# A change to a kernel

A Trainium2 kernel in raw Bass. Each change is traced through the code before it is run; then its result is given, and at the end why.

## The inputs

From the reference program:

~~~python
D_MODEL = 1024
BATCH = 1
SEQ = 128
DEPTH = 2
DEC_BATCH = 1
DEC_SEQ = 512
PAST_LEN = 128
GRID_W = 64
N_MIXERS = 2
N_ATTN_LAYERS = (DEPTH + N_MIXERS - 1) // N_MIXERS
N_SSD_LAYERS = DEPTH // N_MIXERS
N_HEADS = 16
N_KV_HEADS = 4
HEAD_DIM = D_MODEL // N_HEADS
KV_REP = N_HEADS // N_KV_HEADS
ROPE_THETA = 10000.0
Q_BLOCK = 128
SSD_EXPAND = 2
D_INNER = SSD_EXPAND * D_MODEL
SSD_HEAD_DIM = 64
SSD_HEADS = D_INNER // SSD_HEAD_DIM
SSD_GROUPS = 4
SSD_REP = SSD_HEADS // SSD_GROUPS
D_STATE = 128
D_CONV = 5
CHUNK = 128
CONV_DIM = D_INNER + 2 * SSD_GROUPS * D_STATE
IN_PROJ_DIM = D_INNER + CONV_DIM + 2 * SSD_HEADS
N_EXPERTS = 16
N_EXPERT_GROUPS = 4
EXPERTS_PER_GROUP = N_EXPERTS // N_EXPERT_GROUPS
TOP_K = 2
D_FF_EXPERT = D_MODEL // 4
EPS = 1e-6
kernel_name = "hybrid_gqa_ssd_moe_diffusion_step"
F32 = jnp.float32
~~~

The reference program's inputs, by name, type and shape:

~~~text
x_prompt: float32 [1, 128, 1024]
x_sample: float32 [1, 512, 1024]
c: float32 [1, 1024]
c_ctx: float32 [1024]
cache_k: float32 [1, 1, 128, 4, 64]
cache_v: float32 [1, 1, 128, 4, 64]
state_ssm: float32 [1, 1, 2, 32, 64, 128]
mod_w: float32 [2, 1024, 6144]
mod_b: float32 [2, 6144]
norm1_g: float32 [2, 1024]
norm2_g: float32 [2, 1024]
attn_w_qkv: float32 [1, 1024, 1536]
attn_q_norm_g: float32 [1, 64]
attn_k_norm_g: float32 [1, 64]
attn_w_o: float32 [1, 1024, 1024]
ssd_in_proj: float32 [1, 1024, 5184]
ssd_conv_w: float32 [1, 5, 3072]
ssd_conv_b: float32 [1, 3072]
ssd_dt_bias: float32 [1, 2, 32]
ssd_a_log: float32 [1, 2, 32]
ssd_d: float32 [1, 32]
ssd_norm_g: float32 [1, 2048]
ssd_out_proj: float32 [1, 2048, 1024]
router_w: float32 [1024, 16]
router_b: float32 [16]
expert_w_gate: float32 [2, 16, 1024, 256]
expert_w_up: float32 [2, 16, 1024, 256]
expert_w_down: float32 [2, 16, 256, 1024]
~~~

## The kernel

This version passes the check below. Parts that the changes do not touch are left out, as marked.

~~~python
import math
import numpy as np
import concourse.bass as bass
from concourse import mybir
from contextlib import ExitStack
F32 = mybir.dt.float32
I32 = mybir.dt.int32
U32 = mybir.dt.uint32
ALU = mybir.AluOpType
ACT = mybir.ActivationFunctionType
AX = mybir.AxisListType
P = 128
D = 1024
KD = D // P
SEQ, DEC = 128, 512
TOK = SEQ + DEC
NT = TOK // P
PAST = 128
GRID_W = 64
NH, NKV, HD = 16, 4, 64
QK = (NH + NKV) * HD
DI = 2048
SH, SG, SP, SN = 32, 4, 64, 128
# ... lines 24 to 29 left out
PG = 1024
T_ID, T_UP, T_LOW, T_GT, T_LT, T_ONE = (i * P for i in range(6))
T_COS = 6 * P
T_SIN = T_COS + (NT - 1) * HD
# ... lines 34 to 36 left out
T_END = T_SUM + 2
# ... lines 38 to 40 left out
    for at, m in ((T_ID, r == c), (T_UP, r <= c), (T_LOW, r >= c), (T_GT, r > c), (T_LT, r < c), (T_ONE, r >= 0)):
# ... lines 42 to 58 left out
        self.eng, self.sem, self.n = eng, sem, 0
# ... lines 60 to 63 left out
def backbone(nc, x_prompt, x_sample, c, c_ctx, cache_k, cache_v, state_ssm, mod_w, mod_b, norm1_g, norm2_g,
# ... lines 65 to 67 left out
    mod_d = nc.dram_tensor("mod_rows", (2, 2, 2, 3, D), F32, kind="Internal").ap()
    ctx = ExitStack()
    with ctx:
        def sb(name, shape, dt=F32):
            return ctx.enter_context(nc.sbuf_tensor(name, shape, dt))
        def sem(name):
            return ctx.enter_context(nc.semaphore(name))
# ... lines 75 to 77 left out
        tab = sb("tab", [P, T_END])
        ps = ctx.enter_context(nc.psum_tensor("ps", [P, 8, 512], F32))
        psf = ps[:, :, :].rearrange("p b n -> p (b n)")
        def page(at, n, parts=P):
            a = int(at * PG)
            return mem[0:parts, a:a + n]
        ident = tab[:, T_ID:T_ID + P]
        X = page(0, NT * D).rearrange("p (t n) -> p t n", t=NT)
        HT = page(5, KD * TOK).rearrange("p (k n) -> p k n", k=KD)
        WS = [page(10 + 4 * i, 4 * PG).rearrange("p (k n) -> p k n", k=KD) for i in range(3)]
        MB_ROWS = 3 * KD
# ... lines 89 to 97 left out
        small = sb("small", [P, NT * 2 * SH])
# ... lines 99 to 102 left out
        JUNK, G = page(39, D), page(40, D)
        ssq = sb("ssq", [P, 8])
        V = page(34, 6 * 256).rearrange("p (t n) -> p t n", t=6)
# ... lines 106 to 108 left out
        QF = page(39.25, D)
        KDUP = page(40.25, 512).rearrange("p (g two d) -> p g two d", g=NKV, two=2)
        KDC = page(49, 512).rearrange("p (g two d) -> p g two d", g=NKV, two=2)
        KOUT = page(49.5, 256)
        QT = page(41, 8 * TOK).rearrange("p (m n) -> p m n", m=8)
# ... lines 114 to 126 stand in the diff
        zeros = page(49.75, 256)
        route = page(41, 2048)
        def cut(at, *shape):
            v = route[:, at:at + math.prod(shape)]
            return v if len(shape) == 1 else v.rearrange("p (a b) -> p a b", a=shape[0]) if len(shape) == 2 \
# ... lines 132 to 155 left out
        XT = page(44, NT * 512).rearrange("p (t n) -> p t n", t=NT)
        BT, CT = page(46.5, TOK), page(47.125, TOK)
        BK = page(47.75, NT * P).rearrange("p (t n) -> p t n", t=NT)
# ... lines 159 to 173 left out
        CW = page(17.5, 144).rearrange("p (c j) -> p c j", j=6)
# ... lines 175 to 180 left out
        DTB, AROW = page(32, 64), page(32, 128)[:, 64:128]
# ... lines 182 to 190 left out
        s_init, s_x = sem("s_init"), sem("s_x")
        s_condT, s_condS, s_condZ = sem("s_condT"), sem("s_condS"), sem("s_condZ")
        s_w = sems("s_w", 3)
        s_wused = sems("s_wused", 3)
        s_mc, s_mt, s_mrow = sem("s_mc"), sem("s_mt"), sem("s_mrow")
        s_ms, s_mturn, s_mcols = sem("s_ms"), sem("s_mturn"), sem("s_mcols")
        s_apd, s_apa = sem("s_apd"), sem("s_apa")
        s_modst = sems("s_modst", 2)
        s_mb = sems("s_mb", 4)
        o_dve, o_act, o_pool = sem("o_dve"), sem("o_act"), sem("o_pool")
        s_amod = sem("s_amod")
        s_ss, s_var, s_sd = sem("s_ss"), sem("s_var"), sem("s_sd")
        s_hm, s_h, s_ht, s_hT = sem("s_hm"), sem("s_h"), sem("s_ht"), sem("s_hT")
# ... lines 204 to 213 stand in the diff
        (s_wx, s_wbc, s_raw, s_ip, s_u, s_c0, s_cv, s_sl, s_tx, s_txe, s_rt, s_rte, s_xsd, s_st, s_ste, s_fs, s_cb,
         s_cbm, s_E, s_M, s_xs, s_yd, s_yo, s_y, s_D, s_pad) = (sem(n) for n in (
            "s_wx s_wbc s_raw s_ip s_u s_c0 s_cv s_sl s_tx s_txe s_rt s_rte s_xsd s_st s_ste s_fs s_cb "
            "s_cbm s_E s_M s_xs s_yd s_yo s_y s_D s_pad").split())
        s_fso = sems("s_fso", 2)
        s_sub = sems("s_sub", 2)
        s_cst = sem("s_cst")
        s_cq = sems("s_cq", 2)
        s_z, s_zs, s_yz, s_yq, s_ryv, s_ryd, s_yt, s_yte = (
            sem(n) for n in "s_z s_zs s_yz s_yq s_ryv s_ryd s_yt s_yte".split())
        s_op2, s_om, s_xadd, s_out = sem("s_op2"), sem("s_om"), sem("s_xadd"), sem("s_out")
# ... lines 225 to 227 left out
        def moe_sems():
            names = "logit score sel pos slot sc xt xtc gu silu act at atc dn ycopy np all".split()
            m = {n: sem(f"s_e_{n}") for n in names}
            for n in "lgu ldn lxg yst gat".split():
                m[n] = sems(f"s_e_{n}", 2)
            m["x2"], m["wa"], m["wg"] = sem("s_x2"), sem("s_wa"), sem("s_wg")
# ... lines 234 to 242 left out
        def _(sp):
            sp.dma_start(tab[:, :], consts).then_inc(s_init, 16)
# ... lines 245 to 248 left out
            sp.dma_start(X[:, 0, :], x_prompt[0]).then_inc(s_x, 16)
            sp.dma_start(X[:, 1:NT, :], x_sample[0].rearrange("(t p) n -> p t n", p=P)).then_inc(s_x, 16)
            wv = [mod_w[l].rearrange("(k p) (b n) -> b p k n", p=P, n=512) for l in range(2)]
            with sp.Fori(0, 2) as i:
                for j in range(3):
                    sp.wait_ge(s_wused[j], i + 1)
                    sp.dma_start(WS[j], wv[0][i * 3 + j]).then_inc(s_w[j], 16)
            for j in range(3):
                sp.wait_ge(s_wused[j], 3)
                sp.dma_start(WS[j], w_qkv[0].rearrange("(k p) (j n) -> j p k n", p=P, j=3)[j]).then_inc(s_w[j], 16)
# ... lines 259 to 273 stand in the diff
            sp.dma_start(RW[:, :, :], router_w.rearrange("(k p) e -> p k e", p=P)).then_inc(s_rw, 16)
            sp.dma_start(RB[:, :], router_b.partition_broadcast(P)).then_inc(s_rw, 16)
            def expert_loads(l):
                sp.wait_ge(ES["np"], l + 1)
                done = 0 if l == 0 else sp.value_load(npi[0:1, 0:1], min_val=1, max_val=MAXT // 2)
                pairs = sp.value_load(npi[0:1, l:l + 1], min_val=1, max_val=MAXT // 2)
                if l == 0:
                    sp.wait_ge(s_op, NT)
# ... lines 282 to 284 left out
                with sp.Fori(0, pairs) as i:
                    turn = i + done
                    e = [sp.value_load(eoti[0:1, bass.ds(i * 2 + j, 1)], min_val=0, max_val=NE - 1) for j in range(2)]
                    for j in range(2):
                        sp.wait_ge(ES["gu"], turn * 2 + j + 1)
                        sp.dma_start(WS[j][:, :, 0:FF], gv[e[j]]).then_inc(ES["lgu"][j], 16)
                        sp.dma_start(WS[j][:, :, FF:2 * FF], uv[e[j]]).then_inc(ES["lgu"][j], 16)
                        if j == 0:
                            sp.wait_ge(ES["sc"], 2 * NT * 16 * (l + 1))
                            for m in range(2):
                                sp.wait_ge(ES["xt"], turn * 2 + m + 1)
# ... lines 296 to 351 left out
        def _(pe):
# ... lines 353 to 366 left out
            def mod_chunk(j, n):
                pe.wait_ge(s_mcols, n + 1)
                for k in range(KD):
                    q = 32 * (k % 4)
                    last = nc.tensor.matmul(ps[q:q + 32, 7, :], CONDP[:, k, :], WS[j][:, k, :], start=(k < 4), stop=(k >= 4))
                last.then_inc(s_wused[j], 1)
            def mod_turn():
                for m in range(4):
                    last = nc.tensor.matmul(ps[:, 7, 2 * m:2 * m + 2], MS[:, m * P:(m + 1) * P], tab[:, T_SUM:T_END],
                                            start=True, stop=True)
                last.then_inc(s_mturn, 1)
            def mod_rows(q0, q1, n):
                pe.wait_ge(s_mc, n)
                for cc in range(2):
                    last = nc.tensor.transpose(ps[0:(q1 - q0) * MB_ROWS, 6, cc * P:(cc + 1) * P],
                                               MODC[:, cc, q0 * MB_ROWS:q1 * MB_ROWS], ident)
                last.then_inc(s_mt, 1)
# ... lines 384 to 394 left out
            def turn_heads(t):
                src = [QF[:, 0:512], QF[:, 512:1024], KDUP[:, :, :, :].rearrange("p g two d -> p (g two d)")]
                if t == NT:
                    pe.wait_ge(s_kv, 48)
                    src = [KDC[:, :, :, :].rearrange("p g two d -> p (g two d)")]
                else:
                    pe.wait_ge(s_qf, t + 1)
                for r, s in enumerate(src):
                    m = 3 * t + r
                    if m >= 2:
                        pe.wait_ge(s_tqe, m - 1)
                    for a in range(4):
                        last = nc.tensor.transpose(ps[:, 6 + m % 2, a * P:(a + 1) * P], s[:, a * P:(a + 1) * P], ident)
                    last.then_inc(s_tq, 1)
            for j in range(3):
                pe.wait_ge(s_w[j], 3 * 16)
# ... lines 411 to 413 left out
            pe.wait_ge(s_mrow, 1)
            for t in range(NT):
# ... lines 416 to 418 left out
                for j in range(3):
                    for k in range(KD):
                        last = nc.tensor.matmul(ps[:, 3 * (t % 2) + j, :], HT[:, k, t * P:(t + 1) * P], WS[j][:, k, :],
                                                start=(k == 0), stop=(k == KD - 1))
                last.then_inc(s_qkv, 1)
                if t >= 1:
# ... lines 425 to 481 stand in the diff
            for n, j in enumerate((0, 2)):
                pe.wait_ge(s_w[j], 64)
# ... lines 484 to 518 stand in the diff
                pe.wait_ge(s_rw, 32)
                for t in range(NT):
                    pe.wait_ge(s_hT, nn * NT + t + 1)
                    for k in range(KD):
                        last = nc.tensor.matmul(ps[:, 4, t * NE:(t + 1) * NE], HT[:, k, t * P:(t + 1) * P], RW[:, k, :],
# ... lines 524 to 526 left out
                ones = tab[:, T_ONE:T_ONE + P]
                before = tab[:, T_LT:T_LT + P]
# ... lines 529 to 539 left out
                with pe.Fori(0, pairs) as i:
                    turn = i + done
# ... lines 542 to 603 left out
            with pe.Fori(0, SG) as g:
                pe.wait_ge(s_zs, g * 5 + 1)
                for st in range(8):
# ... lines 607 to 621 left out
                    if st == 2 or st >= 4:
# ... lines 623 to 630 left out
                        src = CVT[a % 2] if a > 0 else BT
# ... lines 632 to 692 left out
            for t in range(NT):
                for b in range(2):
# ... lines 695 to 697 left out
                        pe.wait_ge(s_yte, n - 1)
                    for k in range(KD):
                        last = nc.tensor.transpose(psf[:, b * 1024 + k * P:b * 1024 + (k + 1) * P],
                                                   Y[:, t, (b * KD + k) * P:(b * KD + k + 1) * P], ident)
                    last.then_inc(s_yt, 1)
# ... lines 703 to 712 stand in the diff
                    if n >= 4:
                        pe.wait_ge(s_om, n - 3)
                    if n == 0:
                        pe.wait_ge(s_y, SG * 5 + 1)
# ... lines 717 to 724 left out
        def _(act):
# ... lines 726 to 729 left out
            def norm_squares(nn):
# ... lines 731 to 734 left out
                nc.scalar.activation(ssq[:, 5:6], ssq[:, 0:1], ACT.Copy).then_inc(s_ss, 1)
                act.wait_ge(s_var, nn + 1)
                nc.scalar.activation(ssq[:, 0:NT], ssq[:, 0:NT], ACT.Sqrt).then_inc(s_sd, 1)
            def norm_columns(nn):
                for t in range(NT):
                    n = nn * NT + t
                    act.wait_ge(s_ht, n + 1)
                    nc.scalar.activation(HT[:, :, t * P:(t + 1) * P],
                                         psf[:, (n % 2) * 1024:(n % 2) * 1024 + 1024].rearrange("p (k n) -> p k n", k=KD),
                                         ACT.Copy).then_inc(s_hT, 1)
# ... lines 745 to 751 left out
            def mod_rows_out(q0, q1, n):
                act.wait_ge(s_mt, n)
                rows = (q1 - q0) * MB_ROWS
                nc.scalar.activation(MROW[0:rows], ps[0:rows, 6, 0:2 * P].rearrange("b (c n) -> b c n", c=2), ACT.Copy)\
                    .then_inc(s_mrow, 1)
# ... lines 757 to 759 left out
            nc.scalar.activation(COLS0, ps[:, 7, 0:P], ACT.Copy).then_inc(s_condS, 1)
            norm_squares(0)
            norm_columns(0)
            act.wait_ge(s_hT, NT)
# ... lines 764 to 771 stand in the diff
                    nc.scalar.activation(d, ps[:, 6 + m % 2, :].rearrange("p (a n) -> p a n", a=4), ACT.Copy)\
                        .then_inc(s_tqe, 1)
            for t in range(NT):
                b = 3 * (t % 2) * 512
                act.wait_ge(s_qkv, t + 1)
                nc.scalar.activation(SQ, psf[:, b:b + QK], ACT.Square).then_inc(s_sq, 1)
                nc.scalar.activation(V[:, t, :], psf[:, b + QK:b + QK + 256], ACT.Copy).then_inc(s_v, 1)
                act.wait_ge(s_varq, t + 1)
                nc.scalar.activation(rs[:, :], rs[:, :], ACT.Sqrt).then_inc(s_sdq, 1)
# ... lines 781 to 805 stand in the diff
                    act.wait_ge(s_x1, l * NT + t + 1)
                    order(nc.scalar.activation(SQX, X[:, t, :], ACT.Square, accum_out=ssq[:, t:t + 1]))
                nc.scalar.activation(ssq[:, 5:6], ssq[:, 0:1], ACT.Copy).then_inc(s_ss, 1)
                act.wait_ge(s_var, nn + 1)
# ... lines 810 to 817 left out
                with act.Fori(0, pairs) as i:
                    turn = i + done
                    for j in range(2):
                        act.wait_ge(ES["xt"], turn * 2 + j + 3)
                        nc.scalar.activation(XGT[j], psf[:, j * 1024:(j + 1) * 1024].rearrange("p (k n) -> p k n", k=KD),
                                             ACT.Copy).then_inc(ES["xtc"], 1)
                    for j in range(2):
                        act.wait_ge(ES["gu"], turn * 2 + j + 3)
                        nc.scalar.activation(SG_[j], ps[:, 4 + j, 0:FF], ACT.Silu).then_inc(ES["silu"], 1)
                    for j in range(2):
                        act.wait_ge(ES["at"], turn * 2 + j + 2)
                        nc.scalar.activation(AT[j], psf[:, j * 1024:j * 1024 + FF], ACT.Copy).then_inc(ES["atc"], 1)
# ... lines 830 to 870 left out
            with act.Fori(0, SG) as g:
                act.wait_ge(s_D, g * 5 + 1)
                for st in range(9):
                    if st < 6:
# ... lines 875 to 882 left out
                        nc.scalar.activation(AC2[st % 2], U[st % 2][:, 2:2 + AW], ACT.Identity,
                                             scale=CW[:, bass.ds(ch, 1), 2:3].rearrange("p a b -> p (a b)"),
                                             bias=CW[:, bass.ds(ch, 1), 5:6].rearrange("p a b -> p (a b)")).then_inc(s_c0, 1)
                    if 1 <= st <= 6:
# ... lines 887 to 890 left out
                        dst = (BT, CT)[a] if a < 2 else CVT[a % 2]
                        nc.scalar.activation(dst[:, SEQ:TOK], AC2[a % 2][:, 0:DEC], ACT.Silu)
                        nc.scalar.activation(dst[:, 0:SEQ], AC2[a % 2][:, DEC + 2:DEC + 2 + SEQ], ACT.Silu).then_inc(s_sl, 1)
                    if st == 3 or 5 <= st:
                        a = st - 3
                        act.wait_ge(s_tx, g * 5 + max(a - 1, 0) + 1)
                        dst = XT[:, :, (a - 2) * P:(a - 1) * P] if a > 0 else BK
# ... lines 898 to 909 left out
                def square(t):
                    act.wait_ge(s_yz, g * 5 + t + 2)
                    act.wait_ge(s_yq, g * 5 + t + 1)
                    nc.scalar.activation(ZS[t % 2], Y[:, t, bass.ds(g * 512, 512)], ACT.Square,
                                         accum_out=ssy[:, t, bass.ds(g, 1)]).then_inc(s_yq, 1)
# ... lines 915 to 929 left out
        def _(dve):
# ... lines 931 to 933 left out
            def norm_rows(nn):
                half = nn % 2
# ... lines 936 to 954 left out
            def mod_product(j, n, used):
                dve.wait_ge(s_wused[j], used)
                nc.vector.tensor_copy(MS, ps[:, 7, :]).then_inc(s_ms, 1)
            def mod_columns(n):
                dve.wait_ge(s_mturn, n + 1)
                nc.vector.tensor_tensor(MODC[:, :, bass.ds(n * 4, 4)], ps[:, 7, 0:8].rearrange("p (b c) -> p c b", c=2),
                                        bias_cols[:, bass.ds(n * 4, 4)].unsqueeze(1).to_broadcast([P, 2, 4]), ALU.add)\
                    .then_inc(s_mcols, 1)
            def factors(l):
                first = 2 * l * MB_ROWS
# ... lines 965 to 988 left out
            for t in range(NT):
# ... lines 990 to 992 left out
                nc.vector.tensor_scalar(rs[:, :], rs[:, :], 1.0 / HD, EPS, ALU.mult, ALU.add).then_inc(s_varq, 1)
# ... lines 994 to 996 left out
                if t == 1:
                    dve.wait_ge(s_qf, 1)
                nc.vector.tensor_tensor(QN.rearrange("p (h d) -> p h d", d=HD),
                                        psf[:, b:b + QK].rearrange("p (h d) -> p h d", d=HD),
                                        rs[:, :].unsqueeze(2).to_broadcast([P, NH + NKV, HD]), ALU.mult).then_inc(s_qn, 1)
                dve.wait_ge(s_qg, t + 1)
                if t >= 1:
                    dve.wait_ge(s_t2, t)
                    cos = tab[:, T_COS + (t - 1) * HD:T_COS + t * HD].unsqueeze(1).to_broadcast([P, NH + NKV, HD])
                    order(nc.vector.tensor_tensor(QN.rearrange("p (h d) -> p h d", d=HD),
                                                  QN.rearrange("p (h d) -> p h d", d=HD), cos, ALU.mult))
                    dve.wait_ge(s_tq, 3 * t)
                    nc.vector.tensor_tensor(QF, QN[:, 0:D], T2[:, 0:D], ALU.add)
                    nc.vector.tensor_tensor(KDUP,
                                            QN[:, D:QK].rearrange("p (g d) -> p g d", d=HD).unsqueeze(2).to_broadcast([P, NKV, 2, HD]),
                                            T2[:, D:QK].rearrange("p (g d) -> p g d", d=HD).unsqueeze(2).to_broadcast([P, NKV, 2, HD]),
                                            ALU.add).then_inc(s_qf, 1)
                else:
                    nc.vector.tensor_copy(QF, QN[:, 0:D])
# ... lines 1016 to 1060 stand in the diff
                dve.wait_ge(s_op, t + 1)
                b = 2048 + 1024 * (t % 2)
                if t >= 1:
                    dve.wait_ge(s_x1, t)
                nc.vector.tensor_tensor(JUNK, psf[:, b:b + D], MB[0][:, 2, min(t, 1), :], ALU.mult).then_inc(s_opm, 1)
            def moe(l):
# ... lines 1067 to 1071 left out
                order(V_.tensor_tensor(biased, score, RB[:, :].unsqueeze(1).to_broadcast([P, NT, NE]), ALU.add))
# ... lines 1073 to 1135 left out
                with dve.Fori(0, pairs) as i:
                    turn = i + done
# ... lines 1138 to 1153 left out
            bias = DTB.rearrange("p (d h) -> p d h", d=2).unsqueeze(1).to_broadcast([P, NT, 2, SH])
# ... lines 1155 to 1178 left out
            with dve.Fori(0, SG) as g:
# ... lines 1180 to 1191 left out
                for i, (d, cc) in enumerate(UNITS[:6]):
                    src, dst = (cc - 1, cc) if d == 0 else (cc - 1, cc - 2)
# ... lines 1194 to 1273 left out
        def _(pool):
# ... lines 1275 to 1298 left out
            pool.dma_start(V[:, NT, :], cache_v[0, 0].rearrange("p g d -> p (g d)")).then_inc(s_kv, 16)
# ... lines 1300 to 1303 left out
            for t in range(NT):
# ... lines 1305 to 1308 left out
                nc.gpsimd.tensor_tensor(QN[:, D:QK].rearrange("p (h d) -> p h d", d=HD),
                                        QN[:, D:QK].rearrange("p (h d) -> p h d", d=HD),
                                        gqk[:, 1, :].unsqueeze(1).to_broadcast([P, NKV, HD]), ALU.mult).then_inc(s_qg, 1)
                if t >= 1:
                    pool.wait_ge(s_qg, t + 1)
                    sin = tab[:, T_SIN + (t - 1) * HD:T_SIN + t * HD].rearrange("p (a d) -> p a d", a=2)
                    qv = QN.rearrange("p (h a d) -> p a h d", a=2, d=HD // 2)
                    tv = T2.rearrange("p (h a d) -> p a h d", a=2, d=HD // 2)
                    if t >= 2:
                        pool.wait_ge(s_qf, t)
                    for a in range(2):
                        last = nc.gpsimd.tensor_tensor(tv[:, a], qv[:, 1 - a],
                                                       sin[:, a, :].unsqueeze(1).to_broadcast([P, NH + NKV, HD // 2]), ALU.mult)
                    last.then_inc(s_t2, 1)
# ... lines 1323 to 1340 stand in the diff
                pool.wait_ge(s_opm, t + 1)
                nc.gpsimd.tensor_tensor(X[:, t, :], X[:, t, :], JUNK, ALU.add).then_inc(s_x1, 1)
            def moe(l):
                nn = 2 * l + 1
# ... lines 1345 to 1348 left out
                for t in range(NT):
                    pool.wait_ge(s_h, nn * NT + t + 1)
                    for a in range(2):
                        pool.indirect_dma_start(xs_d, bass.IndirectOffsetOnAxis(ap=sloti[:, a, t:t + 1], axis=0),
# ... lines 1353 to 1437 left out
~~~

## The check

Each version is built for the chip and then run in the instruction-level simulator with its race detector on. The run must end, and the outputs must be finite and agree with the reference within bounds. A version can fail by a data race, a semaphore race, a deadlock, NaN or inf, wrong values, a read of memory that it has not written, or a refusal by the build. The simulator fills memory that was never written with NaN and refuses most reads of bytes that still belong to an earlier tile.

## Change 1, to the kernel above

~~~diff
--- before.py
+++ after.py
@@ -114,13 +114,38 @@
         KT = page(46, 4 * 768).rearrange("p (g n) -> p g n", g=4)
         gqk = small[:, P:2 * P].rearrange("p (a d) -> p a d", a=2)
         rs = sb("rs", [P, NH + NKV])
-        PR = [page(35.5 + 0.625 * i, 640) for i in range(2)]
-        PT = [page(36.75 + 0.625 * i, 640) for i in range(2)]
-        QC = page(39.25, D).rearrange("p (m n) -> p m n", m=8)
-        OA = page(28, NT * D).rearrange("p (t n) -> p t n", t=NT)
-        nmx = small[:, 2 * P:2 * P + NH]
-        den = small[:, 2 * P + NH:2 * P + 2 * NH]
-        rden = small[:, 2 * P + 2 * NH:2 * P + 3 * NH]
+        PR = [page(22.75 + 0.5 * i, 512) for i in range(4)]
+        PRC = [page(24.75 + 0.5 * i, 512).rearrange("p (r n) -> p r n", r=4) for i in range(2)]
+        RS = KT[:, :, TOK:]
+        KBD = [page(at, 2 * P) for at in (25.75, 33.75, 35.5, 35.75)]
+        PT = [page(at, 10 * 512).rearrange("p (a j n) -> p a j n", a=2, j=5) for at in (28, 36)]
+        RX = page(49, 512).rearrange("p (r a d) -> p r a d", r=4, a=2)
+        nmx, den, rden = (small[:, 2 * P + NH * i:2 * P + NH * (i + 1)] for i in range(3))
+        nmm, nmc, denc = (small[:, 64 + NH * i:64 + NH * (i + 1)] for i in range(3))
+        PAIRS = NT * NH // 2
+        CTX_PAIRS = NH // 2
+        HALVES = 2 * NT
+        DRAIN = PAIRS + 5
+        def parts(s):
+            pair = s - 1
+            if pair < 0 or pair >= PAIRS:
+                return []
+            cached = ["c"] if pair % 2 == 1 else []
+            return cached if pair < CTX_PAIRS else ["e"] + cached + ["o"]
+        unit, by_dve, by_act = {}, {}, {}
+        for s in range(DRAIN):
+            for u in parts(s):
+                unit[s - 1, u] = len(unit)
+                by = by_act if u == "o" else by_dve
+                by[s - 1, u] = len(by)
+        def copied(n):
+            return (sum(1 for k in by_dve if unit[k] <= n), sum(1 for k in by_act if unit[k] <= n))
+        def blocks(q, k):
+            if q < 0 or q >= HALVES:
+                return []
+            return ([4] if k == 3 else []) if q < 2 else ([0, 1], [2], [3], [4])[k]
+        def mod_number(s):
+            return 8 + (s - CTX_PAIRS - 1) // 2 if s % 2 == 1 and CTX_PAIRS < s < PAIRS else None
         RW = sb("RW", [P, KD, NE])
         RB = sb("RB", [P, NE])
         mark, mk2 = sb("mark", [P, 1]), sb("mk2", [P, 1])
@@ -204,10 +229,9 @@
         s_gqk, s_kv = sem("s_gqk"), sem("s_kv")
         s_qkv, s_sq, s_v, s_varq, s_sdq, s_qn, s_qg, s_t2, s_qf, s_tq, s_tqe = (
             sem(n) for n in "s_qkv s_sq s_v s_varq s_sdq s_qn s_qg s_t2 s_qf s_tq s_tqe".split())
-        s_S, s_max, s_exp, s_T, s_pte, s_pv, s_oev, s_qc = (
-            sem(n) for n in "s_S s_max s_exp s_T s_pte s_pv s_oev s_qc".split())
-        s_ot, s_otT, s_op, s_opm, s_x1 = (sem(n) for n in "s_ot s_otT s_op s_opm s_x1".split())
-        o_rden = sem("o_rden")
+        s_S, s_Sc, s_max, s_exp, s_T, s_ptd, s_pta, s_pv, s_oev, s_rx, s_rs, s_kz = (
+            sem(n) for n in "s_S s_Sc s_max s_exp s_T s_ptd s_pta s_pv s_oev s_rx s_rs s_kz".split())
+        s_op, s_opm, s_x1 = (sem(n) for n in "s_op s_opm s_x1".split())
         o_u, o_cv, o_pv, o_y = sem("o_u"), sem("o_cv"), sem("o_pv"), sem("o_y")
         s_rw, s_zero, s_clear = sem("s_rw"), sem("s_zero"), sem("s_clear")
         s_ssdin, s_pre_pe, s_pre_act, s_pre_dve = (sem(n) for n in "s_ssdin s_pre_pe s_pre_act s_pre_dve".split())
@@ -259,15 +283,19 @@
             sp.dma_start(gqk[:, 0, :], q_g.partition_broadcast(P)).then_inc(s_gqk, 16)
             sp.dma_start(gqk[:, 1, :], k_g.partition_broadcast(P)).then_inc(s_gqk, 16)
             sp.wait_ge(s_qkv, NT)
-            wov = w_o[0].rearrange("(k p) (j n) -> j p k n", p=P, j=2)
-            sp.dma_start(WS[1], wov[1]).then_inc(s_w[1], 16)
+            wov = w_o[0].rearrange("(b a r d) (j n) -> j a b d r n", b=2, a=2, r=4, j=2)
+            def load_wo(j):
+                for a in range(2):
+                    for b in range(2):
+                        sp.dma_start(WS[j][64 * a:64 * a + 64, 4 * b:4 * b + 4, :], wov[j, a, b]).then_inc(s_w[j], 16)
+            load_wo(1)
             for r0, rounds, l, b0 in ((0, 3, 0, 6), (3, 6, 1, 0)):
                 with sp.Fori(0, rounds) as i:
                     for m, j in enumerate((0, 2)):
                         sp.wait_ge(s_wused[j], i + (r0 + 3))
                         sp.dma_start(WS[j], wv[l][i * 2 + (b0 + m)]).then_inc(s_w[j], 16)
             sp.wait_ge(s_wused[0], 12)
-            sp.dma_start(WS[0], wov[0]).then_inc(s_w[0], 16)
+            load_wo(0)
             sp.wait_ge(s_zero, 1)
             sp.dma_start(xs_d.rearrange("(p a) (b n) -> p (a b) n", p=P, n=256),
                          zeros.unsqueeze(1).to_broadcast([P, MAXT * 4, 256])).then_inc(s_clear, 16)
@@ -425,57 +453,56 @@
                     turn_heads(t - 1)
             turn_heads(NT - 1)
             turn_heads(NT)
-            def attend(T, k0, nk, chunks=()):
-                def scores(h):
-                    u = T * NH + h
-                    b, half = h % 2, h % 2
-                    if h == 0:
-                        pe.wait_ge(s_qc, T + 1)
-                    if not (isinstance(T, int) and T == 0 and h < 2):
-                        pe.wait_ge(s_exp, u - 1)
-                    q = QC[64 * half:64 * half + 64, h // 2, :]
-                    kk = KT[64 * half:64 * half + 64, h // 4, :]
-                    n = min(nk, 4) * P
-                    last = nc.tensor.matmul(ps[:, 2 * b, 0:n], q, kk[:, k0 * P:k0 * P + n], start=True, stop=True)
-                    if nk > 4:
-                        last = nc.tensor.matmul(ps[:, 2 * b + 1, 0:P], q, kk[:, k0 * P + n:k0 * P + n + P],
-                                                start=True, stop=True)
-                    last.then_inc(s_S, 1)
-                def turn(h):
-                    u = T * NH + h
-                    pe.wait_ge(s_exp, u + 1)
-                    if not (isinstance(T, int) and T == 0 and h == 0):
-                        pe.wait_ge(s_pte, u)
-                    for j in range(nk):
-                        last = nc.tensor.transpose(psf[:, 2048 + j * P:2048 + (j + 1) * P],
-                                                   PR[h % 2][:, j * P:(j + 1) * P], ident)
-                    last.then_inc(s_T, 1)
-                def values(h):
-                    u = T * NH + h
-                    if h % 8 == 0 and not (isinstance(T, int) and T == 0 and h == 0):
-                        pe.wait_ge(s_oev, 2 * T + h // 8)
-                    pe.wait_ge(s_pte, u + 1)
-                    for j in range(nk):
-                        last = nc.tensor.matmul(ps[:, 6, (h % 8) * HD:(h % 8 + 1) * HD],
-                                                PT[h % 2][:, j * P:(j + 1) * P],
-                                                V[:, k0 + j, (h // 4) * HD:(h // 4 + 1) * HD],
-                                                start=(j == 0), stop=(j == nk - 1))
-                    last.then_inc(s_pv, 1)
-                for s in range(NH + 2):
-                    if chunks and s % 4 == 3:
-                        pe.wait_ge(s_ms, i * 4 + (9 + s // 4))
-                    if s < NH:
-                        scores(s)
-                    if 1 <= s <= NH:
-                        turn(s - 1)
-                    if s >= 2:
-                        values(s - 2)
-                    if chunks and s % 4 == 1 and s < NH:
-                        m, j = s // 4, (0, 2)[s // 4 % 2]
-                        pe.wait_ge(s_w[j], (i * 2 + (5 + m // 2)) * 16)
-                        mod_chunk(j, i * 4 + (8 + m))
-                    if chunks and s % 4 == 3:
-                        mod_turn()
+            def scores(s):
+                T, p = divmod(s, NH // 2)
+                b = 2 * (s % 2)
+                if s >= 2:
+                    pe.wait_ge(s_exp, 2 * s - 2)
+                k0, n = (0, P) if T == 0 else (P, 4 * P)
+                for a in range(2):
+                    half = slice(64 * a, 64 * a + 64)
+                    last = nc.tensor.matmul(ps[:, b + a, 0:n], QT[half, p, T * P:(T + 1) * P], KT[half, p // 2, k0:k0 + n],
+                                            start=True, stop=True)
+                last.then_inc(s_S, 1)
+                if T > 0:
+                    nc.tensor.matmul(ps[:, 4, 128 * b:128 * b + 256], QT[:, p, T * P:(T + 1) * P], KBD[p // 2],
+                                     start=True, stop=True).then_inc(s_Sc, 1)
+            def turn(pair, u):
+                n = unit[pair, u]
+                if n >= 1:
+                    on_dve, on_act = copied(n - 1)
+                    if on_dve:
+                        pe.wait_ge(s_ptd, on_dve)
+                    if on_act:
+                        pe.wait_ge(s_pta, on_act)
+                pe.wait_ge(s_exp, 2 * pair + (1 if u == "e" else 2))
+                for j in range(4):
+                    src = PRC[pair // 2 % 2][:, j, :] if u == "c" else PR[(2 * pair + (u == "o")) % 4][:, j * P:(j + 1) * P]
+                    last = nc.tensor.transpose(ps[:, 5, j * P:(j + 1) * P], src, ident)
+                last.then_inc(s_T, 1)
+            def values(q, j):
+                T, G = divmod(q, 2)
+                if j in (0, 4):
+                    on_dve, on_act = copied(unit[4 * q + 3, "c" if q < 2 else "o"])
+                    pe.wait_ge(s_ptd, on_dve)
+                    if on_act:
+                        pe.wait_ge(s_pta, on_act)
+                    if q >= 1:
+                        pe.wait_ge(s_oev, q)
+                first, final = (q < 2 or j == 0), j == 4
+                tile = 0 if T == 0 else (NT if j == 4 else j + 1)
+                for a in range(2):
+                    g = 2 * G + a
+                    nc.tensor.matmul(ps[64 * a:64 * a + 64, 6, :], V[:, tile, g * HD:(g + 1) * HD], PT[q % 2][:, a, j, :],
+                                     start=first, stop=final)
+            def shares(q, after):
+                pe.wait_ge(s_rx, q + 1)
+                if after is not None:
+                    pe.wait_ge(s_mcols, after + 2)
+                for r in range(4):
+                    last = nc.tensor.matmul(ps[:, 7, r * P:(r + 1) * P], RX[:, r].rearrange("p a d -> p (a d)"), ident,
+                                            start=True, stop=True)
+                last.then_inc(s_pv, 1)
             pe.wait_ge(s_qn, NT)
             pe.wait_ge(s_v, NT)
             pe.wait_ge(s_tqe, 16)
@@ -484,35 +511,49 @@
                 mod_chunk(j, 6 + n)
                 pe.wait_ge(s_ms, 7 + n)
                 mod_turn()
-            attend(0, 0, 1)
-            with pe.Fori(0, NT - 1) as i:
-                attend(i + 1, 1, 5, True)
-            pe.wait_ge(s_oev, 10)
-            mod_rows(1, 4, 2)
-            for s in range(NT + 1):
-                if s < NT:
-                    t = s
-                    if t >= 2:
-                        pe.wait_ge(s_otT, t - 1)
+            for s in range(DRAIN):
+                q, k = divmod(s - 1, 4)
+                q = q - 1
+                units, pieces = parts(s), blocks(q, k)
+                if s < PAIRS:
+                    scores(s)
+                if "e" in units:
+                    turn(s - 1, "e")
+                for j in pieces:
+                    values(q, j)
+                if mod_number(s - 1) is not None:
+                    pe.wait_ge(s_ms, mod_number(s - 1) + 1)
+                    mod_turn()
+                if mod_number(s) is not None:
+                    n = mod_number(s)
+                    j = (0, 2)[n % 2]
+                    pe.wait_ge(s_w[j], (1 + n // 2) * 16)
+                    if q >= 1:
+                        pe.wait_ge(s_oev, q)
+                    mod_chunk(j, n)
+                if "c" in units:
+                    turn(s - 1, "c")
+                if k == 3 and q >= 0:
+                    shares(q, mod_number(s - 1))
+                if "o" in units:
+                    turn(s - 1, "o")
+            pe.wait_ge(s_w[0], 16 * 16)
+            pe.wait_ge(s_w[1], 16 * 7)
+            pe.wait_ge(s_ptd, len(by_dve))
+            pe.wait_ge(s_pta, len(by_act))
+            for t in range(NT):
+                pe.wait_ge(s_oev, 2 * t + 2)
+                if t == 1:
+                    pe.wait_ge(s_oev, HALVES)
+                    mod_rows(1, 4, 2)
+                    pe.wait_ge(s_mrow, 2)
+                if t >= 2:
+                    pe.wait_ge(s_opm, t - 1)
+                for j in range(2):
                     for k in range(KD):
-                        last = nc.tensor.transpose(psf[:, (t % 2) * 1024 + k * P:(t % 2) * 1024 + (k + 1) * P],
-                                                   OA[:, t, k * P:(k + 1) * P], ident)
-                    last.then_inc(s_ot, 1)
-                if s >= 1:
-                    t = s - 1
-                    pe.wait_ge(s_otT, t + 1)
-                    if t == 0:
-                        pe.wait_ge(s_w[0], 16 * 13)
-                        pe.wait_ge(s_w[1], 16 * 4)
-                    if t == 1:
-                        pe.wait_ge(s_mrow, 2)
-                    if t >= 2:
-                        pe.wait_ge(s_opm, t - 1)
-                    for j in range(2):
-                        for k in range(KD):
-                            last = nc.tensor.matmul(ps[:, 4 + 2 * (t % 2) + j, :], HT[:, k, t * P:(t + 1) * P],
-                                                    WS[j][:, k, :], start=(k == 0), stop=(k == KD - 1))
-                    last.then_inc(s_op, 1)
+                        last = nc.tensor.matmul(ps[:, 4 + 2 * (t % 2) + j, :], HT[:, k, t * P:(t + 1) * P], WS[j][:, k, :],
+                                                start=(k == 0), stop=(k == KD - 1))
+                last.then_inc(s_op, 1)
             def moe(l):
                 nn = 2 * l + 1
                 norm_transposes(nn)
@@ -703,10 +744,10 @@
             for a in range(2):
                 if a == 0:
                     pe.wait_ge(s_wbc, 32 * SG + 16)
-                    pe.wait_ge(s_w[0], 16 * 14)
+                    pe.wait_ge(s_w[0], 16 * 17)
                 else:
                     pe.wait_ge(s_w[2], 16 * 13)
-                    pe.wait_ge(s_w[1], 16 * 5)
+                    pe.wait_ge(s_w[1], 16 * 8)
                 for t in range(NT):
                     n = a * NT + t
                     pe.wait_ge(s_yte, 2 * t + 2)
@@ -764,8 +805,7 @@
             modulate(0)
             mod_rows_out(0, 1, 1)
             def head_columns(t):
-                dst = [QT[:, 0:4, t * P:(t + 1) * P], QT[:, 4:8, t * P:(t + 1) * P], KT[:, :, t * P:(t + 1) * P]] \
-                    if t < NT else [KT[:, :, t * P:(t + 1) * P]]
+                dst = [QT[:, 0:4, t * P:(t + 1) * P], QT[:, 4:8, t * P:(t + 1) * P], KT[:, :, t * P:(t + 1) * P]]
                 for r, d in enumerate(dst):
                     m = 3 * t + r
                     act.wait_ge(s_tq, m + 1)
@@ -781,25 +821,56 @@
                 if t >= 1:
                     head_columns(t - 1)
             head_columns(NT - 1)
-            head_columns(NT)
-            def probabilities(T, nk):
-                for h in range(NH):
-                    u = T * NH + h
-                    act.wait_ge(s_max, u + 1)
-                    if not (isinstance(T, int) and T == 0 and h < 2):
-                        act.wait_ge(s_T, u - 1)
-                    nc.scalar.activation(PR[h % 2][:, 0:nk * P], psf[:, 1024 * (h % 2):1024 * (h % 2) + nk * P],
+            act.wait_ge(s_tq, 16)
+            act.wait_ge(s_kz, 1)
+            for g in range(NKV):
+                for a in range(2):
+                    half = slice(64 * a, 64 * a + 64)
+                    last = nc.scalar.activation(KBD[g][half, a * P:(a + 1) * P], ps[half, 7, g * P:(g + 1) * P], ACT.Copy)
+            last.then_inc(s_tqe, 1)
+            def exponentials(s, a):
+                T, p = divmod(s, NH // 2)
+                h = 2 * p + a
+                if a == 0:
+                    act.wait_ge(s_max, s + 1)
+                bank = 2 * (s % 2) + a
+                if T == 0:
+                    if s >= 4:
+                        act.wait_ge(s_T, unit[2 * (s // 2) - 3, "c"] + 1)
+                    nc.scalar.activation(PRC[s // 2 % 2][:, h % 4, :], ps[:, bank, 0:P],
                                          ACT.Exp, bias=nmx[:, h:h + 1], accum_out=den[:, h:h + 1]).then_inc(s_exp, 1)
-            probabilities(0, 1)
-            with act.Fori(0, NT - 1) as i:
-                probabilities(i + 1, 5)
+                    return
+                if s >= CTX_PAIRS + 2:
+                    act.wait_ge(s_T, unit[s - 2, "eo"[a]] + 1)
+                nc.scalar.activation(PR[(2 * s + a) % 4], ps[:, bank, :],
+                                     ACT.Exp, bias=nmx[:, h:h + 1], accum_out=den[:, h:h + 1])
+                if a == 0:
+                    act.wait_ge(s_T, unit[2 * (s // 2) - 3, "c"] + 1)
+                nc.scalar.activation(PRC[s // 2 % 2][:, h % 4, :], ps[:, 4, 256 * (s % 2) + a * P:256 * (s % 2) + (a + 1) * P],
+                                     ACT.Exp, bias=nmx[:, h:h + 1], accum_out=denc[:, h:h + 1]).then_inc(s_exp, 1)
+            def turned_out(pair):
+                q = pair // 4
+                act.wait_ge(s_T, unit[pair, "o"] + 1)
+                if q >= 2:
+                    act.wait_ge(s_pv, q - 1)
+                nc.scalar.activation(PT[q % 2][:, pair // 2 % 2, 0:4, (2 * pair + 1) % 4 * P:((2 * pair + 1) % 4 + 1) * P],
+                                     ps[:, 5, :].rearrange("p (j n) -> p j n", j=4), ACT.Copy).then_inc(s_pta, 1)
+            def shares_out(q):
+                act.wait_ge(s_pv, q + 1)
+                if q >= 1:
+                    act.wait_ge(s_oev, q)
+                nc.scalar.activation(RS, ps[:, 7, :].rearrange("p (r n) -> p r n", r=4), ACT.Copy).then_inc(s_rs, 1)
+            for s in range(DRAIN):
+                q, k = divmod(s - 1, 4)
+                if s < PAIRS:
+                    exponentials(s, 0)
+                    exponentials(s, 1)
+                if k == 3 and q >= 1:
+                    shares_out(q - 1)
+                if "o" in parts(s):
+                    turned_out(s - 1)
             act.wait_ge(s_modst[0], 16)
             mod_rows_out(1, 4, 2)
-            for t in range(NT):
-                act.wait_ge(s_ot, t + 1)
-                nc.scalar.activation(HT[:, :, t * P:(t + 1) * P],
-                                     psf[:, (t % 2) * 1024:(t % 2) * 1024 + 1024].rearrange("p (k n) -> p k n", k=KD),
-                                     ACT.Copy).then_inc(s_otT, 1)
             def moe(l):
                 nn = 2 * l + 1
                 for t in range(NT):
@@ -1016,45 +1087,66 @@
                     nc.vector.tensor_copy(KOUT, QN[:, D:QK])
                     nc.vector.tensor_copy(KDUP, QN[:, D:QK].rearrange("p (g d) -> p g d", d=HD)
                                           .unsqueeze(2).to_broadcast([P, NKV, 2, HD])).then_inc(s_qf, 1)
-            def softmax_parts(T, nk, chunks=False):
-                def row_max(h):
-                    dve.wait_ge(s_S, T * NH + h + 1)
-                    nc.vector.tensor_reduce(nmx[:, h:h + 1], psf[:, 1024 * (h % 2):1024 * (h % 2) + nk * P],
-                                            AX.X, ALU.max, negate=True).then_inc(s_max, 1)
-                def turned(h):
-                    u = T * NH + h
-                    dve.wait_ge(s_T, u + 1)
-                    if not (isinstance(T, int) and T == 0 and h < 2):
-                        dve.wait_ge(s_pv, u - 1)
-                    nc.vector.tensor_copy(PT[h % 2][:, 0:nk * P], psf[:, 2048:2048 + nk * P]).then_inc(s_pte, 1)
-                def normed(half):
-                    dve.wait_ge(s_pv, T * NH + 8 * half + 8)
-                    hs = slice(8 * half, 8 * half + 8)
-                    nc.vector.reciprocal(rden[:, hs], den[:, hs]).then_inc(o_rden, 1)
-                    dve.wait_ge(o_rden, 2 * T + half + 1)
-                    nc.vector.tensor_tensor(
-                        OA[:, T, 512 * half:512 * half + 512].rearrange("p (h d) -> p h d", d=HD),
-                        ps[:, 6, :].rearrange("p (h d) -> p h d", d=HD),
-                        rden[:, hs].unsqueeze(2).to_broadcast([P, 8, HD]), ALU.mult).then_inc(s_oev, 1)
-                for s in range(NH + 1):
-                    if s < NH:
-                        row_max(s)
-                    if s >= 1:
-                        turned(s - 1)
-                    if s == 9:
-                        normed(0)
-                    if chunks and s % 4 == 2:
-                        m, j = s // 4, (0, 2)[s // 4 % 2]
-                        mod_product(j, i * 4 + (8 + m), i * 2 + (5 + m // 2))
-                    if chunks and s % 4 == 0 and s > 0:
-                        mod_columns(i * 4 + (7 + s // 4))
-                normed(1)
+            def row_max(s):
+                T, p = divmod(s, NH // 2)
+                b, hs = 2 * (s % 2), slice(2 * p, 2 * p + 2)
+                dve.wait_ge(s_S, s + 1)
+                if T == 0:
+                    nc.vector.tensor_reduce(nmx[:, hs], ps[:, b:b + 2, 0:P], AX.X, ALU.max, negate=True).then_inc(s_max, 1)
+                    return
+                nc.vector.tensor_reduce(nmm[:, hs], ps[:, b:b + 2, :], AX.X, ALU.max, negate=True)
+                dve.wait_ge(s_Sc, s - CTX_PAIRS + 1)
+                order(nc.vector.tensor_reduce(nmc[:, hs], ps[:, 4, 128 * b:128 * b + 256].rearrange("p (a n) -> p a n", a=2),
+                                              AX.X, ALU.max, negate=True))
+                nc.vector.tensor_tensor(nmx[:, hs], nmm[:, hs], nmc[:, hs], ALU.min).then_inc(s_max, 1)
+            def turned(pair, u):
+                q = pair // 4
+                dve.wait_ge(s_T, unit[pair, u] + 1)
+                if q >= 2:
+                    dve.wait_ge(s_pv, q - 1)
+                if u == "c":
+                    nc.vector.tensor_copy(PT[q % 2][:, pair // 2 % 2, 4, :], ps[:, 5, :]).then_inc(s_ptd, 1)
+                else:
+                    r = 2 * pair % 4
+                    nc.vector.tensor_copy(PT[q % 2][:, pair // 2 % 2, 0:4, r * P:(r + 1) * P],
+                                          ps[:, 5, :].rearrange("p (j n) -> p j n", j=4)).then_inc(s_ptd, 1)
+            def share_rows(q):
+                T, G = divmod(q, 2)
+                hs = slice(8 * G, 8 * G + 8)
+                dve.wait_ge(s_exp, 8 * q + 8)
+                if T > 0:
+                    order(nc.vector.tensor_tensor(den[:, hs], den[:, hs], denc[:, hs], ALU.add))
+                order(nc.vector.reciprocal(rden[:, hs], den[:, hs]))
+                if q >= 1:
+                    dve.wait_ge(s_pv, q)
+                nc.vector.tensor_copy(RX, rden[:, hs].rearrange("p (a r) -> p r a", a=2).unsqueeze(3)
+                                      .to_broadcast([P, 4, 2, HD])).then_inc(s_rx, 1)
+            def normed(q):
+                T, G = divmod(q, 2)
+                dve.wait_ge(s_rs, q + 1)
+                nc.vector.tensor_tensor(HT[:, 4 * G:4 * G + 4, T * P:(T + 1) * P],
+                                        ps[:, 6, :].rearrange("p (r n) -> p r n", r=4), RS, ALU.mult).then_inc(s_oev, 1)
             for n, j in enumerate((0, 2)):
                 mod_product(j, 6 + n, 4)
                 mod_columns(6 + n)
-            softmax_parts(0, 1)
-            with dve.Fori(0, NT - 1) as i:
-                softmax_parts(i + 1, 5, True)
+            for s in range(DRAIN):
+                q, k = divmod(s - 1, 4)
+                q = q - 1
+                if s < PAIRS:
+                    row_max(s)
+                if "e" in parts(s):
+                    turned(s - 1, "e")
+                if mod_number(s - 1) is not None:
+                    mod_columns(mod_number(s - 1))
+                if "c" in parts(s):
+                    turned(s - 1, "c")
+                if k == 2 and 0 <= q < HALVES:
+                    share_rows(q)
+                if k == 3 and q >= 0:
+                    normed(q)
+                if mod_number(s) is not None:
+                    n = mod_number(s)
+                    mod_product((0, 2)[n % 2], n, 1 + n // 2)
             factors(1)
             dve.wait_ge(s_mb[0], 16)
             for t in range(NT):
@@ -1323,18 +1415,14 @@
             pool.wait_ge(s_qf, 1)
             pool.dma_start(new_k[0, 0].rearrange("p g d -> p (g d)"), KOUT).then_inc(s_out, 16)
             pool.dma_start(new_v[0, 0].rearrange("p g d -> p (g d)"), V[:, 0, :]).then_inc(s_out, 16)
-            def query_columns(T):
-                nc.gpsimd.tensor_copy(QC, QT[:, :, bass.ds(T * P, P)] if not isinstance(T, int)
-                                      else QT[:, :, T * P:(T + 1) * P]).then_inc(s_qc, 1)
-            pool.wait_ge(s_tqe, 16)
-            query_columns(0)
-            with pool.Fori(0, NT - 1) as i:
-                pool.wait_ge(s_S, (i + 1) * NH)
-                query_columns(i + 1)
+            pool.wait_ge(s_qf, NT)
+            for g in range(NKV):
+                last = nc.gpsimd.memset(KBD[g], 0.0)
+            last.then_inc(s_kz, 1)
             store_modulation(1, 4, 2)
             for t in range(NT):
                 if t == 3:
-                    pool.wait_ge(s_ot, NT)
+                    pool.wait_ge(s_oev, HALVES)
                     pool.wait_ge(s_modst[1], 16)
                     spread_modulation(0, 1)
                     pool.dma_start(G, norm2_g[0].partition_broadcast(P)).then_inc(s_mb[1], 16)
~~~

### Trace

1. The diff, hunk by hunk.
 - Buffers: PR becomes 4 × 512 at page 22.75 to 24.75, PRC 2 × 512 at 24.75 to 25.75, KBD at 25.75, 33.75, 35.5, 35.75. PT is 2 × 5120 at 28 to 33 and 36 to 41, RX is at 49 to 49.5, RS is the KT tail (columns 640:768), and nmm, nmc, denc sit in `small` at 64 to 112.
 - Semaphores: s_Sc, s_ptd, s_pta, s_rx, s_rs, s_kz are added; s_pte, s_qc, s_ot, s_otT, o_rden go.
 - SP: w_o is loaded in 4 parts per half.
 - PE: scores, turn, values and shares replace attend; the output projection reads HT directly.
 - SSD output counts become 17 and 8.
 - ACT, DVE, Pool: the matching sides; Pool clears KBD, and `pool.wait_ge(s_oev, HALVES)` replaces the s_ot wait.

2. Unit order. `parts(0)` is empty. For T=0, pairs 1, 3, 5, 7 each give "c", units 0 to 3. Pair 8 gives e=4, o=5; pair 9 gives e=6, c=7, o=8; pair 39 ends the list. PE issues e, c, o in one step s, the same order as `unit`. With 32 later pairs the total is 4+32+16+32=84. DVE takes e then c, and `by_dve` counts them in that order. `copied(n-1)` makes each turn into bank 5 wait for every earlier copy out of it.

3. w_o counts. Before, WS[0] reached 13×16 after w_o, so 12 loads precede it; four parts give 16×16. WS[1] was at 4×16, so 3 + 4 = 7 gives 16×7. Later waits 14→17 and 5→8 both move by 3. The expert loads use ES["lgu"]. `s_wused[0] >= 12` is unchanged: mod_number yields s=9,11,…,39, n=8..23, 16 chunks; the old code had 4 per T × 4... for NT-1=4 tiles, m=0..3, also 16. PE waits `(1 + n // 2) * 16`: n=8 gives 5×16, equal to the old i=0, m=0. DVE's `used` is 1+n//2=5, equal too.

4. Does w_o's row order match HT? HT slot 4G+r at partitions 64a+d comes from head g=2G+a, r: row (8G+4a+r)·64+d. The `(b a r d)` view with b=G gives exactly this row for slot 4b+r. It agrees. The DMA view `wov[j,a,b]` is d, r, n onto 64 partitions × 4 × 512, in legal order.

5. Do the scores pick the right heads? Pair p has heads 2p and 2p+1. QT slot p holds transposed columns 128p.., so half a is head 2p+a. KT[:, p//2] is the duplicated KV head p//2 = h//4. The tensors share partition halves, and the two row tiles write different banks b and b+a, so the bank rule about row tiles is met. Context K for T=0 uses k0=0, n=128; the samples use 128:640.

6. Cached keys. turn_heads(NT) transposes KDC as m=15, into bank 6+15%2=7. ACT waits s_tq 16 and reads `ps[half, 7, g*P:(g+1)*P]` into KBD's half a, columns a*P. The last copy makes s_tqe 16, and PE waits `s_tqe, 16`. KBD zeros come from Pool under s_kz after s_qf NT. The product QT·KBD contracts 128 rows, giving head a in its 128 columns. `ps[:, 4, 128*b : +256]` has b 0 or 2, columns 0:256 or 256:512. RS, the KT tail, has no remaining reader as keys.

7. Bank 4 is shared by parity: PE writes s+1's columns while DVE or ACT reads s's columns. Is that a collision? For T>0 PE waits `s_exp >= 2s-2` before scores(s). That says pair s-2 is done, not pair s-1. PE's cached scores for s go into bank 4 while DVE's nmc reduce of s-1 or ACT's Exp of s-1 may be reading bank 4, other columns, same quadrants. The skill's PSUM page says different engines on the same bank and quadrant collide even at disjoint columns. A further look at what orders them is needed.

8. Waits in PE before scores(s), s=10. Step 9 on PE issues scores(9), then turn(8,"e") with `s_exp >= 17` and turn(8,"o") with s_exp ≥ 18, so pair 8's Exps are complete. Pair 9's work is not waited for: turn(9) comes after scores(10). In step 10, scores(10) waits s_exp≥18. DVE's row_max(9) waits s_Sc ≥ 2 then reads bank 4 columns 256:512, and ACT's Exp of pair 9 reads bank 4 later. Nothing between scores(9) and scores(10) waits on s_max or s_exp of pair 9.9. Does another wait order ACT? DVE is covered: turn(8,"o") waits s_ptd for unit 4, and DVE issues `turned(8,"e")` after `row_max(9)` in its strict FIFO. ACT is not: PE waits for no s_pta value in step 9, and ACT issues `turned_out(8)` after both Exps of pair 9. So PE's `ps[:, 4, 0:256]` write for s=10 has no order against ACT's Exp read of `ps[:, 4, 256:512]` for s=9. Likewise `row_max(10)` on DVE can read bank 4 while ACT reads it for pair 9. The bytes are disjoint; the bank and all four quadrants are not.

10. Bank 7. mod_chunk waits s_mcols n+1 and `s_oev, q`; at s=9, q=1, so shares 0 has been consumed. shares(q≥1) waits `after + 2`, one past mod_columns' start. Closed. Bank 6: values waits s_oev q at j=0 or 4, and the projection's t=1 waits HALVES=10. Closed.

11. Reuse of buffers. PRC at s=10 waits unit[7,"c"], the pair group two back, same slot. PR slot (2s+a)%4 waits unit[s-2]. PT[q%2] waits s_pv q-1, incremented by shares(q-2) in PE step 4q, before turn of pair 4q in step 4q+1. RX waits s_pv q; RS waits s_oev q. den of the next T follows row_max(4q+8), issued after share_rows(q) in step 4q+7. All closed. The lines naming MB, QN, T2 and SQ's pages are left out, so PR's overlap with them cannot be judged.

12. Deadlock, steps 7 and 8: share_rows(0) needs s_exp 8, present; shares(0) needs s_rx 1; shares_out(0) needs s_pv 1; normed(0) needs s_rs 1. Each follows earlier work, and ACT's exponentials(8) needs only row_max(8), issued before normed(0). No cycle.

13. Values: the minimum of two negated maxima is the negated joint maximum, denc is added once for T>0, and RX times identity spreads 1/den over the right 64 rows per head. The numbers agree.

14. Forecast: the only fault found is bank 4, which PE, ACT and DVE use with only column parity apart and no wait on pair s-1. It is possible on ordinary schedules from s=10 to the last pair. Whether the check sees it depends on judging by bank rather than by bytes; if by bytes, nothing found here fails. A bank conflict is the likelier first failure.

Verdict before the run: it fails with a data race (chance of passing: 45 in 100).

### Result

The version failed with a data race.

~~~text
PsumBankConflict: PSUM bank conflict (core 0): PE WRITE(ps) and the earlier DVE READ(ps) both use PSUM bank 4, partitions 0-31, and nothing orders them: the earlier instruction is DVE instruction #90 and engine PE is only synchronized with DVE instructions through #88.
Prior Instruction I-4802 : DVE TensorReduce wait:S[s_Sc]>=1 out=[dt.float32@small_set+80:[[320, 128], [1, 2]]] in=[dt.float32@ps_set+2048:[[4096, 128], [128, 2], [1, 128]]] op=AluOpType.max axis=AxisListType.X negate=True  update:S[o_dve]++1
Current Instruction I-960 :  PE Matmult out=[dt.float32@ps_set+2304:[[4096, 128], [1, 256]]] in=[dt.float32@mem_set+26368:[[51200, 128], [1, 256]], dt.float32@mem_set+42752:[[51200, 128], [1, 128]]] start_tensor_calc=True stop_tensor_calc=True tile_size=(128, 128) tile_position=(0, 0)  update:S[s_Sc]++1
~~~

## Trying a fix

Steps 7 and 14 found it. PE's write at `ps_set+2304` (s=9, bank 4) is unordered after DVE #90's read at `ps_set+2048` (s=8); PE knows DVE through #88. PE needs `s_exp` at 2s before the cached product; this covers DVE and ACT together.

~~~diff
--- before.py
+++ after.py
@@ -466,4 +466,5 @@
                 last.then_inc(s_S, 1)
                 if T > 0:
+                    pe.wait_ge(s_exp, 2 * s)
                     nc.tensor.matmul(ps[:, 4, 128 * b:128 * b + 256], QT[:, p, T * P:(T + 1) * P], KBD[p // 2],
                                      start=True, stop=True).then_inc(s_Sc, 1)
~~~

`s_exp` at 2s means both Exps of pair s-1 are done, and they follow `row_max(s-1)`, so no earlier bank 4 reader remains. `row_max(s)` then starts after them through `s_Sc`. The Exps of s-1 need only PE work issued before `scores(s)`, so no cycle is expected. The remaining risk is a hidden fault at later steps or an overlap with left-out pages. Chance of passing: 82 in 100.

The patched version passed the check.

The run confirms that the patched order is enough for the check; the patched version was not run on a chip. The patch cures the fault at `scores(s)`. Of `row_max(s)`, the reduce into `nmc`, which reads bank 4, starts after those Exps through `s_Sc`; its first reduce waits only for `s_S` and reads other banks. It gives up the overlap of the cached product with pair s-1's softmax, and at s=9 holds back `turn(s - 1, "e")`, which there needs only 2s-1 of `s_exp`. At s=8 its wait guards no bank 4 read. The wait and product could also stand right after that turn.

## Why change 1 failed

The rule, from the message and the Trainium skill's PSUM page, goes by bank and quadrant, so disjoint columns do not help. Before the change each parity had its own banks, `2 * b` and `2 * b + 1`, cached block included, so a wait reaching two heads back was enough.

A chip would be harmed if the accesses overlap: that page reports an error and wrong data even at disjoint columns.

The trace in hindsight. Step 7 decided it: one bank split by columns, and a wait reaching only pair s-2. Step 8 then started at s=10, where step 9's "DVE is covered" holds, because `turn(8, "o")` waits for unit 4's copy, issued after `row_max(9)`. It did not try s=9. There the latest DVE work that PE had waited for is the copy into `RX` in `share_rows(0)`, issued in step 7, just ahead of `row_max(8)`.

Step 14, "from s=10 to the last pair", is false: the first is s=9. Step 10, "shares(q≥1) waits", is false for q=9, issued at s=44, where `mod_number(43)` is None; q=8 had already waited for 25. Step 12, "needs only row_max(8)", is false: `exponentials(8, 0)` also waits for `s_T` to reach `unit[5, "c"] + 1`, which is 3; `turn(5, "c")` in PE step 6 gives it, so there is still no cycle.

The result settles step 14's doubt: the checker goes by bank. ACT's unordered read is in no message; the patched version orders it by the same wait, and no run tested it alone. Step 11 left PR's overlap with unprinted pages open; the patched version keeps those addresses and passed.

To carry over. When alternating turns share one PSUM bank in separate columns of the same quadrants, check that each access, read or write, is ordered after every other engine's access of the previous turn, beginning with the earliest turns, where waits from later stages are not yet in force.
